# A change to a kernel

A Trainium2 kernel in Tile. Each change is traced through the code before it is run; then its result is given, and at the end why.

## The inputs

From the reference program:

~~~python
D_MODEL = 4096
BATCH = 1
SEQ = 256
DEPTH = 1
PLE_DIM = 256
EPS = 1e-6
NEG_INF = -1e30
MLA_HEADS = 16
Q_LORA = 1024
KV_LORA = 512
QK_NOPE = 128
QK_ROPE = 64
V_HEAD = 128
MLA_WIDTH = MLA_HEADS * V_HEAD
ROPE_THETA = 10000.0
Q_BLOCK = 128
DIL_HEADS = 16
DIL_HEAD_DIM = 128
DIL_WIDTH = DIL_HEADS * DIL_HEAD_DIM
DIL_PATTERNS = ((128, 1), (512, 4), (2048, 16))
ALIBI_MAX_BIAS = 8.0
MIX_WIDTH = MLA_WIDTH + DIL_WIDTH
IN_SPLITS = (Q_LORA, KV_LORA, QK_ROPE, MLA_WIDTH, DIL_WIDTH, DIL_WIDTH, DIL_WIDTH, DIL_WIDTH)
IN_WIDTH = sum(IN_SPLITS)
kernel_name = 'hybrid_mla_dilated_encoder_layer'
_drawn_inputs = setup_inputs
def setup_inputs(seed: int = 0) -> dict:
    key = jax.random.key(seed)
    ks = jax.random.split(key, 16)
    def dense(k, shape):
        return jax.random.normal(k, shape, jnp.float32) * shape[-2] ** -0.5
    def gain(k, shape):
        return 1.0 + 0.1 * jax.random.normal(k, shape, jnp.float32)
    return {
        'x': jax.random.normal(ks[0], (BATCH, SEQ, D_MODEL), jnp.float32),
        'p': jax.random.normal(ks[1], (DEPTH, BATCH, SEQ, PLE_DIM), jnp.float32),
        'positions': jnp.broadcast_to(jnp.arange(SEQ, dtype=jnp.int32)[None, :], (BATCH, SEQ)),
        'g_mix': gain(ks[2], (DEPTH, D_MODEL)),
        'w_in': dense(ks[3], (DEPTH, D_MODEL, IN_WIDTH)),
        'g_q_latent': gain(ks[4], (DEPTH, Q_LORA)),
        'w_uq': dense(ks[5], (DEPTH, Q_LORA, MLA_HEADS * (QK_NOPE + QK_ROPE))),
        'g_kv_latent': gain(ks[6], (DEPTH, KV_LORA)),
        'w_ukv': dense(ks[7], (DEPTH, KV_LORA, MLA_HEADS * (QK_NOPE + V_HEAD))),
        'g_out_mla': gain(ks[8], (DEPTH, MLA_WIDTH)),
        'g_out_dil': gain(ks[9], (DEPTH, DIL_WIDTH)),
        'w_out': dense(ks[10], (DEPTH, MIX_WIDTH, D_MODEL)),
        'w_ple': dense(ks[11], (DEPTH, PLE_DIM, D_MODEL)),
        'g_ple': gain(ks[12], (DEPTH, D_MODEL)),
        'w_ple_gate': dense(ks[13], (DEPTH, D_MODEL, D_MODEL)),
        'g_final': gain(ks[14], (D_MODEL,)),
    }
def setup_inputs(seed=0):
    import zlib
    import numpy as np
    out = dict(_drawn_inputs(seed))
    spreads = {}
    factors = {'g_ple': 3.513}
    for name, (base, spread) in spreads.items():
        noise = np.random.default_rng([zlib.crc32(name.encode()), seed]).standard_normal(out[name].shape)
        drawn = base * np.exp(spread * noise) if base else spread * noise
        out[name] = jnp.asarray(drawn.astype(out[name].dtype))
    for name, factor in factors.items():
        out[name] = (out[name] * factor).astype(out[name].dtype)
    return out
~~~

## The kernel

This version passes the check below. Parts that the changes do not touch are left out, as marked.

~~~python
import math
from contextlib import ExitStack
import numpy as np
import concourse.bass as bass
import concourse.tile as tile
from concourse import mybir
from concourse.masks import make_identity
from concourse._compat import with_exitstack
F32 = mybir.dt.float32
F32R = mybir.dt.float32r
I32 = mybir.dt.int32
AF = mybir.ActivationFunctionType
ALU = mybir.AluOpType
AX = mybir.AxisListType
P = 128
S = 256
NT = S // P
DM = 4096
HEADS = 16
Q_LORA, KV_LORA, NOPE, ROPE, HD = 1024, 512, 128, 64, 128
# ... lines 21 to 25 left out
OFF_GA = Q_LORA + KV_LORA + ROPE
# ... lines 27 to 36 left out
    both = np.stack([dist, n]).reshape(2, NT, P, S).transpose(2, 0, 1, 3)
# ... lines 38 to 44 left out
    rest, out = 2 * Fraction(int(digits), 10 ** (len(digits) - 1)), []
    for _ in range(n):
# ... lines 47 to 52 left out
class Chunk:
    def __init__(self, src, nk, n, lhs, banks, done, needs=lambda j: (), per=2, ts=(0, 1), keep=None):
        self.src, self.nk, self.n, self.lhs, self.banks = src, nk, n, lhs, banks
        self.done, self.needs, self.per, self.ts, self.keep = done, needs, per, ts, keep
        self.ps = None
@with_exitstack
def encoder_layer(ctx: ExitStack, tc: tile.TileContext, x, p, positions, g_mix, w_in, g_q_latent, w_uq,
# ... lines 60 to 63 left out
    w_in, w_uq, w_ukv, w_out, w_ple, w_ple_gate = (w[0] for w in (w_in, w_uq, w_ukv, w_out, w_ple, w_ple_gate))
    cp = ctx.enter_context(tc.tile_pool(name="cp", bufs=1))
    wp = ctx.enter_context(tc.tile_pool(name="wp", bufs=3))
    sp = ctx.enter_context(tc.tile_pool(name="sp", bufs=1))
    pp = ctx.enter_context(tc.tile_pool(name="pp", bufs=1, space=bass.MemoryType.PSUM))
    ctx.enter_context(tc.manual_schedule())
    names = {}
    def slot(tag, shape, dtype=F32):
        names[tag] = names.get(tag, 0) + 1
        return sp.tile([P, *shape], dtype, tag=tag, name=f"{tag}_{names[tag]}")
    def bank(tag, shape, bufs=1):
# ... lines 75 to 77 left out
    def turn_bank(shape):
        turns.append(turns.pop(0))
        return bank(turns[-1], shape)
    def plain(t):
        return t.bitcast(F32)
    def split(hi, lo, src, scale=None):
        if scale is None:
            nc.scalar.activation(hi, src, AF.Copy)
            nc.vector.tensor_tensor(lo, src, plain(hi), op=ALU.subtract)
        else:
            nc.scalar.activation(hi, src, AF.Copy, scale=scale)
            nc.vector.scalar_tensor_tensor(lo, src, scale, plain(hi), op0=ALU.mult, op1=ALU.subtract)
# ... lines 90 to 98 left out
        nc.tensor.matmul(ps, ah, bh, start=start, stop=False)
        nc.tensor.matmul(ps, ah, bl, start=False, stop=False)
        nc.tensor.matmul(ps, al, bh, start=False, stop=stop)
    ident = cp.tile([P, P], F32, name="ident")
# ... lines 103 to 105 left out
    st = cp.tile([P, 128], F32, name="st")
# ... lines 107 to 116 left out
    G, at = {"mix": gT[:, :32]}, 0
    for key, g, n in rows:
        nc.gpsimd.dma_start(gains[at:at + n, 1, :], g[0].rearrange("(k p) -> k p", p=P))
        G[key] = gT[:, 32 + at:32 + at + n]
# ... lines 121 to 127 left out
    def turn_gains(i, at, n):
        tp = turn_bank([2 * S])
# ... lines 130 to 171 left out
        nc.gpsimd.tensor_tensor(dst, dst, tmp, op=ALU.add)
# ... lines 173 to 180 left out
        for _ in range(3):
# ... lines 182 to 185 left out
    flags, urgent, waiting, running = set(), [], [], []
    ticks = [0, -9]
    def spawn(task):
        urgent.append(task)
    def advance():
        ticks[0] += 1
        if waiting and len(running) < 5 and ticks[0] - ticks[1] >= waiting[0][2] and waiting[0][0] <= flags:
            running.append(waiting.pop(0)[1])
# ... lines 194 to 198 left out
    xT = [[slot(f"A{half}{i}", [8, S], F32R) for half in "hl"] for i in range(4)]
    xs, sq = {}, stat(NT * 8).rearrange("p (t c) -> p t c", t=NT)
    junk = cp.tile([P, 512], F32, name="junk")
# ... lines 202 to 222 left out
    def x_bank(b):
        tp = turn_bank([2, S])
        x_turn(b, (tp[:, 0], tp[:, 1]))
        kts = slice(2 * b, 2 * b + 2)
        at = slice(2 * b % 8, 2 * b % 8 + 2)
        split_rows(*(q[:, at] for q in xT[b // 4]), tp, G["mix"][:, kts])
        x_square(b)
    rx, rxq, rxh = stat(NT), stat(NT), stat(NT)
# ... lines 231 to 235 left out
        nc.vector.tensor_scalar(rxh, rx, 0.5, None, op0=ALU.mult)
    def lhs_x(kt):
# ... lines 238 to 241 left out
    T7 = {}
    sums = stat(NT * 6).rearrange("p (c t) -> p c t", t=NT)
    def turn_c(bs):
        for b in bs:
            tp = turn_bank([2, S])
# ... lines 247 to 251 left out
            key, o = ("q", 2 * b) if b < 4 else ("kv", 2 * b - 8)
            split_rows(*(q[:, o:o + 2] for q in cT[key]), tp, G[key][:, o:o + 2])
            yield
    def done_a(i):
        def task(ps):
            if i == 0:
# ... lines 258 to 261 left out
                kv = slot("B6", [2, 4, S], F32R)
                cT["q"], cT["kv"] = (qh, ql), (kv[:, 0], kv[:, 1])
            for t in range(NT):
                dst = c_tok[t][:, 400 * i:400 * (i + 1)]
# ... lines 266 to 295 left out
    def latents():
        kpe = slot("T6", [2, NT, 2, ROPE])
        for t in range(NT):
            for d in range(2):
                nc.gpsimd.tensor_copy(kpe[:, 1, t, d], c_tok[t][:, Q_LORA + KV_LORA:OFF_GA])
        rk = slot("T5", [NT, 2, ROPE])
        rotate(rk, kpe[:, 1], kpe[:, 0], 2)
        pe = slot("T7", [4, S], F32R)
        T7["pe"] = pe
        for _ in range(3):
            yield
        tp = turn_bank([2, S])
        for t in range(NT):
            nc.tensor.transpose(tp[:, 0, t * P:(t + 1) * P], rk[:, t].rearrange("p d r -> p (d r)"), ident)
        yield
        split(pe[:, 0], pe[:, 1], tp[:, 0])
        flags.add("kpe")
    ya = [None, None]
    E = {}
    def attend(h, q_src, k_src, pe, v, y, dil):
        tp = turn_bank([4, P])
# ... lines 317 to 322 stand in the diff
        if dil:
            flags.add(("read", h))
        yield
        s = bank("s", [NT, S])
        for t in range(NT):
            a = tuple(qk[:, i, t * P:(t + 1) * P] for i in range(2))
            b = tuple(qk[:, i, S:] for i in range(2))
            mm(s[:, t], a, b, True, pe is None)
            if pe is not None:
# ... lines 332 to 337 stand in the diff
        nmax, l, rl = E["s"][:, i, 0], E["s"][:, i, 1], E["s"][:, i, 2]
        if not dil:
            nc.vector.tensor_reduce(nmax, s, axis=AX.X, op=ALU.max, negate=True)
            for t in range(NT):
                nc.scalar.activation(e[:, t], s[:, t], AF.Exp, bias=nmax[:, t:t + 1], accum_out=l[:, t:t + 1])
        else:
            flat = "p a b -> p (a b)"
            nc.vector.scalar_tensor_tensor(e.rearrange(flat), E["d"][:, 0].rearrange(flat), -SLOPES[h],
                                           s.rearrange(flat), op0=ALU.mult, op1=ALU.add)
            nc.vector.tensor_reduce(nmax, e, axis=AX.X, op=ALU.max, negate=True)
# ... lines 348 to 364 left out
        tp = turn_bank([NT, S])
# ... lines 366 to 386 left out
    def by_token(a):
        return a.rearrange("p (t c) -> p t c", t=NT)
    def y_rows(y, h):
        return y[h // 8][:, h % 8]
    pairs = {}
    def done_uq(i):
        def task(ps):
            q = slot("T5", [NT, 2, NOPE + ROPE])
            kq = slot("T6", [1024])
            pairs[i] = {"q": q, "kq": kq}
            for t in range(NT):
                nc.scalar.activation(q[:, t].rearrange("p h c -> p (h c)"), ps[t], AF.Copy, scale=rqs[:, t:t + 1])
            both = kq[:, 512:].rearrange("p (t h d r) -> p t h d r", t=NT, h=2, d=2)
            rotate(both[:, :, :, 0], q[:, :, :, NOPE:], both[:, :, :, 1], 2)
            yield
            yield
            nc.scalar.activation(both[:, :, :, 1], both[:, :, :, 0], AF.Copy)
            yield
            tp = turn_bank([2, S])
            for h in range(2):
                for t in range(NT):
# ... lines 408 to 413 stand in the diff
            pairs[i]["pe"] = pe
            flags.add(("uq", i))
        return task
    def done_uk(i):
        def task(ps):
            if i == 0:
                E["t"] = slot("T4", [2, NT, S])
                E["s"] = stat(2 * 3 * NT).rearrange("p (i a t) -> p i a t", i=2, a=3)
                for j in range(2):
                    ya[j] = slot(f"B{2 + j}", [8, S])
# ... lines 424 to 426 left out
            for t in range(NT):
                kv = ps[t].rearrange("p (h a d) -> p h a d", h=2, a=2)
                sc = rkv[:, t:t + 1]
                nc.vector.tensor_scalar(k[:, t], kv[:, :, 0], sc, None, op0=ALU.mult)
                split(v[:, 0, t], v[:, 1, t], kv[:, :, 1], sc)
            for hh in range(2):
                h = 2 * i + hh
                waiting.append(({("uq", i)}, attend(
# ... lines 435 to 437 left out
                    (lambda hh=hh: pr["pe"][:, hh], tuple(T7["pe"][:, j] for j in range(2))),
                    lambda kt, hh=hh: tuple(v[:, j, kt, hh] for j in range(2)),
                    y_rows(ya, h), False), 2))
            yield
        return task
    def lhs_c(key):
        return lambda kt: (cT[key][0][:, kt], cT[key][1][:, kt])
    us, yT = {}, {}
    ry = {0: stat(NT), 1: stat(NT)}
    def y_stats(dil):
        while not all(("head", dil, h) in flags for h in range(HEADS)):
            yield
        yield
        tp = turn_bank([2 * S])
        for t in range(NT):
            nc.tensor.matmul(tp[:, t:t + 1], acc[:, t * P:(t + 1) * P], ones, start=True, stop=True)
        yield
        yield from rsqrt_mean(ry[dil], tp[:, :NT], WIDTH)
# ... lines 456 to 461 stand in the diff
            for t in range(NT):
# ... lines 463 to 504 stand in the diff
            while not all(("head", 1, h) in flags for h in range(HEADS if c else HEADS // 2)):
                yield
            both = slot(tag, [2, 4, S], F32R)
            yT[c] = [both[:, 0], both[:, 1]]
            for b in range(2):
                at = slice(4 * (c % 2) + 2 * b, 4 * (c % 2) + 2 * b + 2)
                split(*(q[:, 2 * b:2 * b + 2] for q in yT[c]), ya[c // 2][:, at])
                yield
            flags.add(("yT", 0, c))
    D = {}
    D_TAGS = {("q", 0): ("B5",), ("k", 0): ("B7a", "B7b"), ("v", 0): ("B0",),
              ("q", 1): ("B6",), ("k", 1): ("B4",), ("v", 1): ("B1",)}
    def d_cols(key, h):
        return D[key, h // 8][h // 4 % 2][:, :, h % 4 * HD:(h % 4 + 1) * HD]
    def yb_rows(h):
        return d_cols("q", h)
    def d_mid(key, blk):
        def task():
# ... lines 523 to 525 left out
            else:
                both = slot(tags[0], [2, NT, 512])
# ... lines 528 to 534 left out
            def add(h, t, m, old):
                nc.vector.scalar_tensor_tensor(d[h][:, t], ps[m], sc[t], old, op0=ALU.mult, op1=ALU.add)
# ... lines 537 to 546 left out
    def d_done(key, blk):
        def task():
            d = D[key]
            sc = [(rxq if key[0] == "q" else rx)[:, t:t + 1] for t in range(NT)]
            for m, t, h in (("M2", 0, 0), ("X", 1, 1), ("M3", 0, 1), ("M4", 1, 0)):
                nc.vector.scalar_tensor_tensor(d[h][:, t], blk.ps[m], sc[t], d[h][:, t], op0=ALU.mult, op1=ALU.add)
            if key == ("v", 1):
                E["t"] = slot("T4", [2, NT, S])
                for h in range(HEADS):
                    waiting.append((set(), attend(
                        h, lambda t, h=h: d_cols("q", h)[:, t], lambda t, h=h: d_cols("k", h)[:, t], None,
                        d_cols("v", h), yb_rows(h), True), 2 + h % 2))
                spawn(y_stats(1))
                spawn(split_ya())
            yield
        return task
# ... lines 563 to 578 left out
    def x1_turn(c):
        hi, lo = x1_piece(c)
        for b in range(2):
            tp = turn_bank([2, S])
# ... lines 583 to 588 left out
            split_rows(hi[:, 2 * b:2 * b + 2], lo[:, 2 * b:2 * b + 2], tp, G["ple"][:, kts])
        flags.add(("x1T", c))
        if c == 7:
            tot = stat(NT)
            nc.vector.tensor_reduce(tot, ss1, axis=AX.X, op=ALU.add)
            yield from rsqrt_mean(r1h, tot, DM)
            nc.vector.tensor_scalar(r1h, r1h, 0.5, None, op0=ALU.mult)
            flags.add("r1")
    def done_o(c):
        def task(ps):
            for t in range(NT):
                nc.vector.tensor_tensor(x1[c][:, t], ps[t], x1[c][:, t], op=ALU.add)
                nc.scalar.activation(junk, x1[c][:, t], AF.Square, accum_out=ss1[:, t, c:c + 1])
            yield
            yield from x1_turn(c)
        return task
    WP = ["wp"] * 3
# ... lines 606 to 622 stand in the diff
                self.ps[m] = bank(self.tags[m], [Q])
            self.left[m] -= 1
            mm(self.ps[m], a, b, first, self.left[m] == 0)
        def load(self, kt):
            r = wp.tile([P, 2, Q], F32, tag="raw", name=f"raw_{kt}", bufs=RAW)
            nc.sync.dma_start(r.rearrange("p a b -> p (a b)"), self.w[kt * P:(kt + 1) * P, :])
            return r
        def plain_step(self, kt):
            box = []
            def run(hi, lo):
                a = [tuple(q[:, t * P:(t + 1) * P] for q in self.lhs(kt)) for t in range(NT)]
                for m, t, h in (("M2", 0, 0), ("X", 1, 1), ("M3", 0, 1), ("M4", 1, 0)):
                    self.product(m, a[t], (hi[:, h], lo[:, h]))
            def both(hi, lo):
                split(hi, lo, box[0])
            return [Step(lambda: box.append(self.load(kt)), both, run, self.needs(kt), 1)]
        def fast_steps(self, j):
# ... lines 640 to 642 left out
            S = lambda n: (lambda: self.sums[j][n])
            def sub(dst, a, b):
                nc.vector.tensor_tensor(dst, a, b, op=ALU.subtract)
            def split1(hi, lo):
                if isinstance(self.tmp, tuple):
                    T.extend(slot(b, [2, Q]) for b in self.tmp)
                else:
                    both = slot(self.tmp, [4, Q])
                    T.extend((both[:, :2], both[:, 2:]))
                sub(T[0][:, 0], r[0][:, 1], r[0][:, 0])
                sub(T[0][:, 1], r[0][:, 1], r[1][:, 1])
                split(hi[:, 0], lo[:, 0], r[0][:, 0])
            def split2(hi, lo):
                nc.scalar.activation(hi, r[1], AF.Copy)
                sub(T[1][:, 0], r[1][:, 1], T[0][:, 0])
                sub(T[1][:, 1], r[1][:, 0], T[1][:, 0])
                nc.vector.tensor_tensor(lo, r[1], plain(hi), op=ALU.subtract)
            def run(*which):
                def go(hi, lo):
# ... lines 662 to 681 stand in the diff
                two(ALU.subtract, u[:, 1], u[:, 0], a[:, 0])
                two(ALU.subtract, u[:, 2], a[:, 1], a[:, 0])
                two(ALU.subtract, u[:, 3], a[:, 2], u[:, 1])
                yield
                d = dst(j)
                split(d[:, 0], d[:, 1], u)
                out[j] = [(d[:, 0, i], d[:, 1, i]) for i in range(4)]
                flags.add((name, j))
# ... lines 690 to 705 stand in the diff
            ps, u = blk.ps, slot("Q0", [Q])
            x11, x21, x12, x22 = (x1[2 * k + h][:, t] for h in range(2) for t in range(NT))
            def add(d, a, b):
                nc.vector.tensor_tensor(d, a, b, op=ALU.add)
            nc.scalar.activation(u, ps["M1"], AF.Copy)
            add(x11, x11, ps["M1"])
            add(u, u, ps["M6"])
            add(x12, x12, ps["M5"])
            add(x12, x12, u)
            yield
            add(u, u, ps["M7"])
            add(x22, x22, ps["M5"])
            add(x21, x21, u)
            add(x22, x22, u)
            yield
        return task
    def out_done(k, blk):
        def task():
            quarters = ((0, 0, "M2"), (1, 1, "X"), (0, 1, "M3"), (1, 0, "M4"))
            for t, h, m in quarters:
                xc = x1[2 * k + h][:, t]
                nc.vector.tensor_tensor(xc, xc, blk.ps[m], op=ALU.add)
            yield
            turns_ = [x1_turn(2 * k + h) for h in range(2)]
            for h in range(2):
                for t in range(NT):
                    c = 2 * k + h
                    nc.scalar.activation(junk, x1[c][:, t], AF.Square, accum_out=ss1[:, t, c:c + 1])
                yield from turns_[h]
        return task
    pT, ple, gF, U = [], {}, [], []
# ... lines 737 to 740 left out
    def z_dst(j):
# ... lines 742 to 745 left out
        elif j in (1, 3):
            both = slot(f"B{2 + j // 2}", [2, 2, 4, P], F32R)
            zs[j], zs[j + 1] = both[:, 0], both[:, 1]
        elif j == 5:
            zs[5] = slot("B7a", [2, 4, P], F32R)
            rest = slot("T6", [2, Q])
            P4[1, 0], P4[1, 1] = rest[:, 0], rest[:, 1]
        return zs[j]
    def lhs_x1(kt):
        return tuple(q[:, kt % 8] for q in x1T[kt // 8])
    x1_s = {}
    def x1_sums():
# ... lines 758 to 764 left out
    def wide_ple(k):
        ps = {}
        def step(kt):
            box = []
            def load():
                box.append(wp.tile([P, 2, Q], F32, tag="raw", name=f"raw_e{kt}", bufs=RAW))
# ... lines 771 to 787 left out
    def wide_mid(k, blk):
        def task():
            e = blk.e = slot("B1", [4, Q])
            ps = blk.ps
            nc.scalar.activation(e[:, 0], ps["M1"], AF.Copy)
            for d, a, b in ((3, 0, "M6"), (1, 3, "M5"), (2, 3, "M7"), (3, 2, "M5")):
                nc.vector.tensor_tensor(e[:, d], e[:, a], ps[b], op=ALU.add)
            flags.add(("mid", k))
            yield
        return task
    def wide_done(k, blk):
        def task():
            e, ps = blk.e, blk.ps
            quarters = ((0, 0, 0, "M2"), (3, 1, 1, "X"), (1, 0, 1, "M3"), (2, 1, 0, "M4"))
            for i, t, h, m in quarters:
                nc.vector.tensor_tensor(e[:, i], e[:, i], ps[m], op=ALU.add)
            yield
            for n in range(6):
                for i, t, h, m in quarters[n:n + 1]:
                    nc.scalar.activation(e[:, i], e[:, i], AF.Tanh, scale=r1h[:, t:t + 1])
                for i, t, h, m in quarters[n - 1:n] if n else ():
                    u, xc = e[:, i], x1[2 * k + h][:, t]
                    nc.vector.scalar_tensor_tensor(u, u, 1.0, P4[t, h], op0=ALU.add, op1=ALU.mult)
                    nc.vector.tensor_tensor(xc, u, xc, op=ALU.add)
                for i, t, h, m in quarters[n - 2:n - 1] if n > 1 else ():
                    xc = x1[2 * k + h][:, t]
                    nc.scalar.activation(e[:, i], xc, AF.Square, accum_out=ss2[:, t, 2 * k + h:2 * k + h + 1])
                yield
        return task
    def load_p():
# ... lines 818 to 822 left out
        tp = turn_bank([2, S])
# ... lines 824 to 831 left out
    def done_p(c):
        def task(ps):
            ple[c] = ps
            yield
# ... lines 836 to 840 left out
    def done_g(c, ts=(0, 1)):
        lo, n = blocks[c]
        def task(ps):
# ... lines 844 to 884 left out
        for _ in range(3):
# ... lines 886 to 902 left out
    M = ("m0", "m1"), ("m2", "m3")
    turn = [0]
    def banks():
        turn[0] ^= 1
        return M[turn[0]]
    steps = []
    def add(ch, lo=0, hi=None):
        steps.extend((ch, j) for j in range(lo, ch.nk // ch.per if hi is None else hi))
    def cols(w, lo, n):
        return w[:, lo:lo + n]
    def from_x(lo, n, done):
# ... lines 914 to 952 stand in the diff
    def only(*tags):
# ... lines 954 to 976 stand in the diff
            hook(len(steps) + 8, lambda: spawn(y_sums()))
# ... lines 978 to 991 stand in the diff
            hook(len(steps) + 6, lambda: spawn(x1_sums()))
            hook(len(steps) + 11, lambda: spawn(load_p()))
        add(Chunk(cols(w_out, 512 * c, 512), 32, 512, lhs_y, ("m2", "m3") if c == 6 else ("m0", "m1"), done_o(c), need_y))
    kept = [("B1",), ("B4",), ("B5",), ("B6",), ("B7a", "T6")]
    stay = []
    def embed(c, lo, n, tags):
# ... lines 998 to 1005 stand in the diff
    hooks[wide_end + 2] = lambda: (load_g(0), load_g(1), spawn(late_gains()))
    tail_banks = {6: (("m0", "m1"), ("t0", "t1")), 7: (("m2", "o"), ("s", "m3")), 8: (("m0", "m1"), ("t0", "t1"))}
    for c, (lo, n) in enumerate(blocks):
        if c < 2 * WIDE:
            continue
        w, per = cols(w_ple_gate, lo, n), 1024 // n
        small = embed(c, lo, n, tail_banks[c][1])
        def gate(done, **k):
            return Chunk(w, 32, n, lhs_x1, tail_banks[c][0], done,
                         lambda j, per=per: [("x1T", kt // 4) for kt in range(per * j, per * (j + 1))], per=per, **k)
# ... lines 1016 to 1019 left out
            add(small)
            add(g, half)
        else:
            add(small)
            for t in range(NT):
                add(gate(done_g(c, (t,)), ts=(t,), keep=(stay, t == 0)))
    raw, halves = {}, {}
# ... lines 1027 to 1033 stand in the diff
            self.frees = 0 if kept_before else 1
            self.own = kept_before or ch.keep and j < len(kept)
        def fetch(self):
            ch, j, i = self.ch, self.j, self.i
            raw[i] = wp.tile([P, ch.per, ch.n], F32, tag="raw", name=f"raw{i}", bufs=RAW)
            w = ch.per * P
            for k in range(ch.per) if i == 0 else (slice(None),):
                src = ch.src[w * j:w * (j + 1), :].rearrange("(k p) n -> p k n", p=P)
                nc.sync.dma_start(raw[i][:, k], src[:, k])
        def halves(self):
            ch, j = self.ch, self.j
            if ch.keep and not ch.keep[1]:
                return ch.keep[0][j]
            if ch.keep and j < len(kept):
                if len(kept[j]) == 2:
                    return tuple(slot(b, [ch.per, ch.n], F32R) for b in kept[j])
                both = slot(kept[j][0], [2, ch.per, ch.n], F32R)
                return both[:, 0], both[:, 1]
            return None
        def split(self, hi, lo):
            ch, i = self.ch, self.i
            if ch.keep and not ch.keep[1]:
                return
            r = raw.pop(i)
            for k in range(ch.per) if i == 0 else (slice(None),):
                if i == 0:
                    split(*lhs_x(k), first[k], G["mix"][:, k:k + 1])
                split(hi[:, k], lo[:, k], r[:, k])
            if ch.keep:
                ch.keep[0].append((hi, lo))
        def run(self, hi, lo):
            ch, j = self.ch, self.j
            if j == 0:
                ch.ps = [bank(b, [512]) for b in ch.banks]
            for k in range(ch.per):
                kt = ch.per * j + k
                a = ch.lhs(kt)
                for t in ch.ts:
                    mm(ch.ps[t][:, :ch.n], tuple(q[:, t * P:(t + 1) * P] for q in a), (hi[:, k], lo[:, k]),
                       kt == 0, kt == ch.nk - 1)
            if ch.per * (j + 1) == ch.nk:
# ... lines 1075 to 1092 stand in the diff
        if isinstance(tag, tuple):
            return tuple(slot(q, shape, F32R) for q in tag)
        both = slot(tag, [2, *shape], F32R)
        return both[:, 0], both[:, 1]
    ran = [-1]
    fetched, held, converted = [0], [0], [0]
    def fetch(upto):
        while fetched[0] < min(upto, len(steps)):
            st = steps[fetched[0]]
            n = 0 if st.load is None else 2 if isinstance(st.load, tuple) else 1
            if held[0] + n > RAW:
                return
            if n:
                for f in st.load if n == 2 else (st.load,):
# ... lines 1107 to 1109 left out
    def convert(upto):
        while converted[0] < min(upto, len(steps)):
# ... lines 1112 to 1114 left out
            st = steps[i]
# ... lines 1116 to 1136 left out
        for _ in range(n):
            nc.tensor.matmul(w, warm[:, :P], warm[:, :512], start=True, stop=True)
    warm_up(WARM[0])
    for _ in turn_gains(0, 0, 32):
# ... lines 1141 to 1145 left out
    for i, step in enumerate(steps):
# ... lines 1147 to 1150 left out
        lead = i + AHEAD + (3 if len(step.ring) > 3 else max(0, min(3, i - (len(steps) - 25))))
# ... lines 1152 to 1163 left out
        while not all(f in flags for f in step.needs):
# ... lines 1165 to 1168 left out
        ran[0] = i
# ... lines 1170 to 1177 left out
    while urgent or running or waiting:
# ... lines 1179 to 1181 left out
def kernel(**inputs):
# ... lines 1183 to 1186 left out
    for name, a in [(n, np.ascontiguousarray(inputs[n])) for n in _INS] + list(constants().items()):
        arrays[f"in_{name}_dram"] = a
        args.append(nc.dram_tensor(f"in_{name}_dram", a.shape, mybir.dt.from_np(a.dtype), kind="ExternalInput").ap())
# ... lines 1190 to 1194 left out
~~~

## The check

Each version is built for the chip and then run in the instruction-level simulator with its race detector on. The run must end, and the outputs must be finite and agree with the reference within bounds. A version can fail by a data race, a semaphore race, a deadlock, NaN or inf, wrong values, a read of memory that it has not written, or a refusal by the build. The simulator fills memory that was never written with NaN and refuses most reads of bytes that still belong to an earlier tile. Tile gives a tile its slot at its first write; tiles of one tag take their slots in the order in which the code first writes them, while other ready work may be reordered; a deadlock over slots is found when the kernel is built. The race detector takes semaphore waits and drains, with what follows from them, as order. Queue order serves between TensorE's matmuls and transposes, except in the row-tile case below; on another engine it does not order a compute instruction's write after an earlier compute instruction's read, whatever the distance. It also counts as data races, when nothing orders them, two engines on one PSUM bank and 32-partition quadrant, reads included; two matmuls from different row tiles of one tiling mode into one bank and quadrant; and two Pool instructions in which different Q7 cores both read or both write the same 16 partitions, the cores being counted from each operand's start partition. A wait on an engine's compute instruction covers its earlier compute instructions. Most reads of SBUF or PSUM bytes last written under another tensor's name are refused, padding included.

## Change 1, to the kernel above

~~~diff
--- before.py
+++ after.py
@@ -317,6 +317,7 @@
         for t in range(NT):
             nc.tensor.transpose(tp[:, t], q_src(t), ident)
             nc.tensor.transpose(tp[:, NT + t], k_src(t), ident)
+        flags.add(("took", dil, h))
         yield
         qk = slot(f"T{h % 2}", [2, 4 * P], F32R)
         split(qk[:, 0], qk[:, 1], tp.rearrange("p a b -> p (a b)"))
@@ -332,6 +333,7 @@
                 both = pe[0]()[:, t * P:(t + 1) * P]
                 nc.tensor.matmul(s[:, t], both, pe[1][0], start=False, stop=False)
                 nc.tensor.matmul(s[:, t], both, pe[1][1], start=False, stop=True)
+        flags.add(("scored", dil, h))
         yield
         i = h % 2
         e = E["t"][:, i]
@@ -408,6 +410,8 @@
                     nc.tensor.transpose(tp[:, h, t * P:(t + 1) * P], both[:, t, h].rearrange("p d r -> p (d r)"),
                                         ident)
             yield
+            while i and not all(("scored", 0, 2 * i - 1 - n) in flags for n in range(2)):
+                yield
             pe = slot("Q0", [2, S], F32R)
             nc.scalar.activation(pe, tp, AF.Copy)
             nc.vector.tensor_tensor(pe[ROPE:], tp[ROPE:], plain(pe[ROPE:]), op=ALU.subtract)
@@ -456,6 +460,44 @@
         nc.vector.tensor_tensor(ry[dil], ry[dil], rxh, op=ALU.mult)
         flags.add(("ry", dil))
     U_TAGS = ("B7a", "B7b", "T5", "T6"), ("T7", "B7a", "B7b", "T4")
+    def gate_rest(dil, c, u):
+        while ("ry", dil) not in flags or (c and ("turned", dil, c - 1) not in flags):
+            yield
+        yield
+        for t in range(NT):
+            nc.scalar.activation(u[:, t], u[:, t], AF.Copy, scale=ry[dil][:, t:t + 1])
+        yield
+        yield
+        for b in range(2):
+            w = u[:, :, S * b:S * (b + 1)]
+            tp = turn_bank([2, S])
+            for k in range(2):
+                for t in range(NT):
+                    nc.tensor.transpose(tp[:, k, t * P:(t + 1) * P], w[:, t, k * P:(k + 1) * P], ident)
+            if b:
+                flags.add(("turned", dil, c))
+            yield
+            for k in range(2):
+                h = 4 * c + 2 * b + k
+                g = G["ob" if dil else "oa"][:, h:h + 1]
+                y = yb_rows(h) if dil else by_token(y_rows(ya, h))
+                nc.vector.scalar_tensor_tensor(by_token(w[:, k]) if dil else y, y, g, by_token(tp[:, k]),
+                                               op0=ALU.mult, op1=ALU.mult)
+        if not dil:
+            flags.add(("gated", c))
+            return
+        while (("yT", 0, 3) if c == 0 else ("yT", 1, 1)) not in flags and c != 1:
+            yield
+        if c == 2:
+            yt = [slot(b, [4, S], F32R) for b in ("B7a", "T6")]
+        else:
+            both = slot({0: "B3", 1: "B5", 3: "B6"}[c], [2, 4, S], F32R)
+            yt = [both[:, 0], both[:, 1]]
+        yT[4 + c] = yt
+        for b in range(2):
+            yield
+            split(*(q[:, 2 * b:2 * b + 2] for q in yt), u[:, :, S * b:S * (b + 1)])
+        flags.add(("yT", 1, c))
     def done_gate(dil, c):
         def task(ps):
             u = slot(U_TAGS[dil][c], [NT, 512])
@@ -463,42 +505,41 @@
                 nc.scalar.activation(u[:, t], ps[t], AF.Tanh, scale=rxh[:, t:t + 1])
                 nc.vector.scalar_tensor_tensor(u[:, t], u[:, t], 1.0, ps[t], op0=ALU.add, op1=ALU.mult)
                 yield
-            while ("ry", dil) not in flags or (c and ("turned", dil, c - 1) not in flags):
-                yield
-            yield
-            for t in range(NT):
-                nc.scalar.activation(u[:, t], u[:, t], AF.Copy, scale=ry[dil][:, t:t + 1])
-            yield
-            for b in range(2):
-                w = u[:, :, S * b:S * (b + 1)]
-                tp = turn_bank([2, S])
-                for k in range(2):
-                    for t in range(NT):
-                        nc.tensor.transpose(tp[:, k, t * P:(t + 1) * P], w[:, t, k * P:(k + 1) * P], ident)
-                if b:
-                    flags.add(("turned", dil, c))
-                yield
-                for k in range(2):
-                    h = 4 * c + 2 * b + k
-                    g = G["ob" if dil else "oa"][:, h:h + 1]
-                    y = yb_rows(h) if dil else by_token(y_rows(ya, h))
-                    nc.vector.scalar_tensor_tensor(by_token(w[:, k]) if dil else y, y, g, by_token(tp[:, k]),
-                                                   op0=ALU.mult, op1=ALU.mult)
-            if not dil:
-                flags.add(("gated", c))
-                return
-            while (("yT", 0, 3) if c == 0 else ("yT", 1, 1)) not in flags and c != 1:
-                yield
-            if c == 2:
-                yt = [slot(b, [4, S], F32R) for b in ("B7a", "T6")]
+            yield from gate_rest(dil, c, u)
+        return task
+    QUARTERS = (0, 0, "M2"), (1, 1, "X"), (0, 1, "M3"), (1, 0, "M4")
+    def gate_mid(tags, blk):
+        def task():
+            if len(tags) == 2:
+                e = [slot(b, [NT, Q]) for b in tags]
             else:
-                both = slot({0: "B3", 1: "B5", 3: "B6"}[c], [2, 4, S], F32R)
-                yt = [both[:, 0], both[:, 1]]
-            yT[4 + c] = yt
-            for b in range(2):
-                yield
-                split(*(q[:, 2 * b:2 * b + 2] for q in yt), u[:, :, S * b:S * (b + 1)])
-            flags.add(("yT", 1, c))
+                both = slot(tags[0], [2, NT, Q])
+                e = [both[:, 0], both[:, 1]]
+            blk.e, ps = e, blk.ps
+            nc.scalar.activation(e[0][:, 0], ps["M1"], AF.Copy)
+            for d, a, b in (((1, 1), (0, 0), "M6"), ((1, 0), (1, 1), "M5"), ((0, 1), (1, 1), "M7"),
+                            ((1, 1), (0, 1), "M5")):
+                nc.vector.tensor_tensor(e[d[0]][:, d[1]], e[a[0]][:, a[1]], ps[b], op=ALU.add)
+            flags.add(("mid", blk.key))
+            yield
+        return task
+    def gate_done(dil, c, blk, temps):
+        def task():
+            e, ps = blk.e, blk.ps
+            for t, h, m in QUARTERS:
+                nc.vector.tensor_tensor(e[h][:, t], e[h][:, t], ps[m], op=ALU.add)
+            yield
+            w = temps()
+            for h in range(3):
+                for t in range(NT):
+                    if h:
+                        nc.vector.scalar_tensor_tensor(e[h - 1][:, t], w[t], 1.0, e[h - 1][:, t], op0=ALU.add,
+                                                       op1=ALU.mult)
+                    if h < 2:
+                        nc.scalar.activation(w[t], e[h][:, t], AF.Tanh, scale=rxh[:, t:t + 1])
+                yield
+            for h in range(2):
+                spawn(gate_rest(dil, c + h, e[h]))
         return task
     def split_ya():
         for c, tag in enumerate(("B0", "B1", "B2", "B4")):
@@ -606,17 +647,17 @@
     class Step:
         def __init__(self, load, split, run, needs=(), frees=0):
             self.load, self.split, self.run, self.needs, self.frees, self.after = load, split, run, needs, frees, None
-            self.ring = WP
+            self.ring, self.ring_id = WP, None
     Q = 512
     class Block:
         NAMES = "M2", "X", "M3", "M4", "M1", "M5", "M6", "M7"
         def __init__(self, w, lhs, sums, name, order, needs, tags, tmp, ring):
             self.w, self.lhs, self.sums, self.name, self.needs, self.tmp = w, lhs, sums, name, needs, tmp
             self.ring, self.tags = ring, dict(zip(self.NAMES, tags))
-            self.ps, self.left = {}, {}
-            for kind, _ in order:
-                for m in ("M1", "M5", "M7", "M6", "M4", "M2", "M3") if kind == "fast" else ("M2", "X", "M3", "M4"):
-                    self.left[m] = self.left.get(m, 0) + (1 if kind == "fast" else 2)
+            self.ps, self.left, self.fast_needs = {}, {}, []
+            n = order.count("f") // 4
+            for m in self.NAMES:
+                self.left[m] = {"M2": 32 - n, "X": 32 - 2 * n, "M3": 32 - n, "M4": 32 - n}.get(m, n)
         def product(self, m, a, b):
             first = m not in self.ps
             if first:
@@ -662,20 +703,26 @@
                     for i, (m, a) in enumerate(which):
                         self.product(m, a(), (hi[:, i], lo[:, i]))
                 return go
-            needs = [*self.needs(2 * j), *self.needs(2 * j + 1), (self.name, j)]
+            needs = [*self.needs(2 * j), *self.needs(2 * j + 1), (self.name, j), *self.fast_needs]
             return [
                 Step(tuple(lambda k=k: r.append(self.load(k)) for k in (2 * j, 2 * j + 1)), split1, run(("M1", A11)), needs, 1),
                 Step(None, split2, run(("M2", A12), ("M3", S(3))), needs, 1),
                 Step(None, lambda hi, lo: split(hi, lo, T[0]), run(("M5", S(0)), ("M7", S(2))), needs, 0),
                 Step(None, lambda hi, lo: split(hi, lo, T[1]), run(("M6", S(1)), ("M4", A22)), needs, 0),
             ]
-    def add_sums(n, pair, dst, tmp, name, out):
+    def add_sums(n, pair, dst, tmp, name, out, free=lambda j: True):
         def task():
             def two(op, d, a, b):
                 nc.vector.tensor_tensor(d, a, b, op=op)
-            w = slot(tmp, [2, 8, P])
+            if isinstance(tmp, tuple):
+                w = [slot(b, [8, P]) for b in tmp]
+            else:
+                both = slot(tmp, [2, 8, P])
+                w = [both[:, 0], both[:, 1]]
             for j in range(n):
-                a, u = w[:, j % 2, :4], w[:, j % 2, 4:]
+                while not free(j):
+                    yield
+                a, u = w[j % 2][:, :4], w[j % 2][:, 4:]
                 hi, lo = (q.rearrange("p k (t c) -> p (k t) c", t=NT) for q in pair(j))
                 two(ALU.add, a, plain(hi), plain(lo))
                 two(ALU.add, u[:, 0], a[:, 1], a[:, 3])
@@ -690,16 +737,16 @@
                 yield
         return task()
     y_s, zy = {}, {}
-    WIDE_O, FAST_O = 3, 6
+    WIDE_O, FAST_O = 3, 8
     def zy_dst(j):
         if j % 2 == 0:
-            both = slot(("Ah0", "Al0", "Ah1")[j // 2], [2, 2, 4, P], F32R)
+            both = slot(("Ah0", "Al0", "Ah1", "Al1")[j // 2], [2, 2, 4, P], F32R)
             zy[j], zy[j + 1] = both[:, 0], both[:, 1]
         return zy[j]
     def y_sums():
         while not all(("yT", 0, c) in flags for c in range(FAST_O // 2)):
             yield
-        yield from add_sums(FAST_O, lambda j: [q[:, 2 * (j % 2):2 * (j % 2) + 2] for q in yT[j // 2]], zy_dst, "Al1",
+        yield from add_sums(FAST_O, lambda j: [q[:, 2 * (j % 2):2 * (j % 2) + 2] for q in yT[j // 2]], zy_dst, ("T2", "T3"),
                             "y_sums", y_s)
     def out_mid(k, blk):
         def task():
@@ -914,39 +961,43 @@
         return Chunk(cols(w_in, lo, n), 32, n, lhs_x, banks(), done)
     for i in range(4):
         add(from_x(400 * i, 400, done_a(i)))
-    add(from_x(OFF_GA, 512, done_gate(0, 0)))
-    ga1 = from_x(OFF_GA + 512, 512, done_gate(0, 1))
-    other = banks()
-    for i in range(8):
-        add(ga1, 2 * i, 2 * i + 1)
-        add(Chunk(cols(w_uq, 384 * i, 384), 8, 384, lhs_c("q"), other, done_uq(i), lambda j: ["latents"]))
-        add(ga1, 2 * i + 1, 2 * i + 2)
-        add(Chunk(cols(w_ukv, 512 * i, 512), 4, 512, lhs_c("kv"), other, done_uk(i), lambda j: ["latents"]))
-    for c in (2, 3):
-        add(from_x(OFF_GA + 512 * c, 512, done_gate(0, c)))
     hooks = {}
     EVEN, ODD = ("m0", "m1", "s", "o", "m2", "m3", "t0", "t1"), ("m2", "m3", "t0", "t1", "m0", "m1", "s", "o")
     LAST = "m2", "m3", "s", "o", "m0", "m1", "t0", "t1"
-    def mix(shape):
-        n = shape.count("S")
-        fast, plain_ = iter(range(n)), iter(range(n, 16))
-        return [("ple", 0) if x == "e" else ("fast", next(fast)) if x == "S" else ("plain", next(plain_)) for x in shape]
+    FAST_COST, PLAIN_COST, PLAIN_TIME = (1.8, 2.3, 1.15, 1.15), 1.15, 2.73
+    FAST_TIME = 0.69, 1.37, 1.37, 1.37
+    def spread(n, lead, trail, extra=()):
+        rest = 32 - 2 * n - lead - trail
+        order, debt, k = ["c"] * lead, 0.0, 0
+        rate = (n * sum(FAST_COST) + rest * PLAIN_COST) / (n * sum(FAST_TIME) + rest * PLAIN_TIME)
+        while k < 4 * n or rest:
+            if k < 4 * n and (debt <= 0 or not rest):
+                order.append("f")
+                debt += FAST_COST[k % 4] - rate * FAST_TIME[k % 4]
+                k += 1
+            else:
+                order.append("c")
+                rest -= 1
+                debt += PLAIN_COST - rate * PLAIN_TIME
+        order += ["c"] * trail
+        for at in extra:
+            order.insert(at, "e")
+        return order
     def lay(blk, order, mid, done, ple=None):
-        last = max(i for i, o in enumerate(order) if o[0] == "fast")
-        for i, (kind, j) in enumerate(order):
-            if kind == "fast":
-                new = blk.fast_steps(j)
-            elif kind == "ple":
-                new = ple
-            else:
-                new = [x for kt in (2 * j, 2 * j + 1) for x in blk.plain_step(kt)]
+        last = max(i for i, o in enumerate(order) if o == "f")
+        n = order.count("f") // 4
+        fast = (x for j in range(n) for x in blk.fast_steps(j))
+        plain_ = (x for kt in range(2 * n, 32) for x in blk.plain_step(kt))
+        for i, kind in enumerate(order):
+            new = {"f": lambda: [next(fast)], "c": lambda: [next(plain_)], "e": lambda: ple}[kind]()
             if i == last:
                 new[-1].after = mid
             if i == len(order) - 1:
                 new[-1].after = done
             for x in new:
-                x.ring = blk.ring
+                x.ring, x.ring_id = blk.ring, blk
             steps.extend(new)
+        return len(steps) - len(order) + last
     def hook(at, f):
         assert at not in hooks
         hooks[at] = f
@@ -954,23 +1005,76 @@
         def go():
             turns[:] = tags
         return go
-    x_s = {}
-    z_tags = "T0", "T1", "T2", "T3", "T4", "T7"
+    x_s, FAST_X = {}, 8
+    X_BANKS = "m0", "m1", "m2", "m3", "s", "o", "t0", "t1"
+    Y_BANKS = "s", "o", "t0", "t1", "m0", "m1", "m2", "m3"
+    z_tags = "T0", "T1", "T2", "T3", "T4", "T7", "T5", "T6"
+    z0_tags = "B2", "B3", "T0"
+    def x_pair(j):
+        return [q[:, 2 * (j % 4):2 * (j % 4) + 2] for q in xT[j // 4]]
+    early_z = {}
+    def z0_dst(j):
+        if j % 2 == 0 and j < 4:
+            both = slot(("B2", "B3")[j // 2], [2, 2, 4, P], F32R)
+            early_z[j], early_z[j + 1] = both[:, 0], both[:, 1]
+        elif j >= 4:
+            early_z[j] = slot(("T0", "T1")[j - 4], [2, 4, P], F32R)
+        return early_z[j]
+    x_s0 = {}
     def x_sums():
-        while ("ry", 0) not in flags:
-            yield
-        yield from add_sums(6, lambda j: [q[:, 2 * (j % 4):2 * (j % 4) + 2] for q in xT[j // 4]],
-                            lambda j: slot(z_tags[j], [2, 4, P], F32R), "B0", "x_sums", x_s)
-    hook(64 + 16 + 64, lambda: spawn(y_stats(0)))
-    hook(64 + 16 + 64 + 12, lambda: spawn(x_sums()))
-    gated_rings = {("T4", "T7"): ("mid", ("k", 1)), "Al1": ("y_sums", FAST_O - 1)}
+        while not all(("head", 0, h) in flags for h in range(HEADS)):
+            yield
+        yield from add_sums(FAST_X, x_pair, lambda j: slot(z_tags[j], [2, 4, P], F32R), "B0", "x_sums", x_s)
+    allowed = {}
+    def until(blk, tag, step):
+        allowed[tag, blk] = lambda i: i < step
+    def after(blk, tag, flag):
+        allowed[tag, blk] = lambda i: flag in flags
+    def between(blk, tag, since, step):
+        allowed[tag, blk] = lambda i: ran[0] >= since and i < step
+    def halves_of(tag):
+        both = slot(tag, [NT, Q])
+        return [both[:, t] for t in range(NT)]
+    FAST_GA = 6
+    hook(20, lambda: spawn(add_sums(FAST_GA, x_pair, z0_dst, ("T2", "T3"), "x_sums0", x_s0)))
+    hook(49, only("m2", "m3"))
+    order = spread(FAST_GA, 10, 4)
+    blk = Block(cols(w_in, OFF_GA, 1024), lhs_x, x_s0, "x_sums0", order, lambda kt: (), Y_BANKS, ("T2", "T3"),
+                WP + [("B7a", "B7b"), ("T4", "T5")])
+    blk.key, blk.fast_needs = "ga0", ["latents", "kpe"]
+    mid_step = lay(blk, order, gate_mid(("B7a", "B7b"), blk), gate_done(0, 0, blk, lambda: halves_of("B3")))
+    until(blk, ("B7a", "B7b"), mid_step)
+    between(blk, ("T4", "T5"), 70, mid_step)
+    hook(len(steps), only("t0", "t1"))
+    for i in range(8):
+        add(Chunk(cols(w_uq, 384 * i, 384), 8, 384, lhs_c("q"), ("m0", "m1"), done_uq(i),
+                  lambda j, i=i: ["latents"] + [("took", 0, 2 * i - 1 - n) for n in range(2) if i and j == 3]))
+        add(Chunk(cols(w_ukv, 512 * i, 512), 4, 512, lhs_c("kv"), ("m2", "m3"), done_uk(i), lambda j: ["latents"]))
+    hook(len(steps) - 1, lambda: (spawn(y_stats(0)), spawn(x_sums())))
+    order = spread(6, 12, 2)
+    blk = Block(cols(w_in, OFF_GA + 1024, 1024), lhs_x, x_s, "x_sums", order, lambda kt: (), X_BANKS, "B4",
+                WP + ["B5", "B6", "B0"])
+    blk.key, blk.fast_needs = "ga1", [("gated", 1)]
+    ga1_start = len(steps)
+    mid_step = lay(blk, order, gate_mid(("B6",), blk), gate_done(0, 2, blk, lambda: [junk, slot("Q0", [Q])]))
+    between(blk, "B5", ga1_start - 1, len(steps))
+    between(blk, "B6", ga1_start - 1, mid_step)
+    after(blk, "B0", ("x_sums", FAST_X - 1))
+    hook(len(steps), only("m0", "m1", "m2", "m3"))
     for n, key in enumerate((key, i) for i in range(2) for key in "qkv"):
         off = {"q": OFF_Q, "k": OFF_K, "v": OFF_V}[key[0]] + 1024 * key[1]
-        order = mix("CCCCSCSCSCSCSCSC" if n < 5 else "CCCCCSCCSCCSCCSC")
-        ring = (["B4", "B6"], ["B4", "B6"], ["B4", "B6"], ["B4", "B1"], ["B1"], [("T4", "T7")])[n]
-        blk = Block(w_in[:, off:off + 1024], lhs_x, x_s, "x_sums", order, lambda kt: (), (EVEN, ODD)[n % 2],
-                    "B1" if n < 3 else ("T5", "T6"), WP + ring)
-        lay(blk, order, d_mid(key, blk), d_done(key, blk))
+        order = spread((6, 8, 8, 8, 8, 4)[n], (7, 4, 4, 4, 4, 8)[n], 2)
+        ring = (["B4", "B6", "B0"], ["B4", "B6", "B0"], ["B4", "B6", "B0"], ["B4", "B6"], ["B4"], [("T4", "T7"), "B1"])[n]
+        blk = Block(w_in[:, off:off + 1024], lhs_x, x_s, "x_sums", order, lambda kt: (), (Y_BANKS, X_BANKS)[n % 2],
+                    "B1" if n < 5 else ("T5", "T6"), WP + ring)
+        mid_step = lay(blk, order, d_mid(key, blk), d_done(key, blk))
+        if n == 0:
+            blk.fast_needs = [("gated", 3)]
+            after(blk, "B6", ("gated", 3))
+        if n >= 2:
+            until(blk, ("B0", "B6", "B4", "B1")[n - 2], mid_step)
+        if n == 5:
+            after(blk, ("T4", "T7"), ("mid", ("k", 1)))
     beside = [len(steps), len(steps) + 64]
     for c in range(4):
         if c == 3:
@@ -978,14 +1082,20 @@
         ch = from_x(OFF_GB + 512 * c, 512, done_gate(1, c))
         ch.banks = M[c % 2]
         add(ch)
+    first_out = len(steps) - 1
     for k in range(WIDE_O):
-        hook(len(steps), only(*(("t0", "t1"), ("m0", "m1"), ("m2", "m3"))[k]))
+        hook(len(steps), only(*(("t0", "t1"), ("m0", "m1", "s", "o"), ("m2", "m3", "t0", "t1"))[k]))
         for h in range(2):
             hook(len(steps) + 4 + h, lambda c=2 * k + h: load_res(c))
-        order = mix(("CCCCCCSCSCSCSCCC", "CCCSCSCSCSCSCSCC", "CCCSCCSCCSCCSCCC")[k])
+        order = spread(*((4, 8, 4), (8, 5, 4), (4, 4, 4))[k])
         blk = Block(w_out[:, 1024 * k:1024 * (k + 1)], lhs_y, y_s, "y_sums", order, lambda kt: need_y(kt // 2),
-                    (EVEN, ODD)[k % 2], "Al2" if k < 2 else "Al1", WP + (["Ah2", "Al1"] if k < 2 else [("B7b", "T7")]))
+                    (EVEN, ODD)[k % 2], "Al2" if k < 2 else "Al1", WP + (["Ah3", "Al3", "Ah2"], ["Ah2"], ["Ah1", ("B7b", "T7")])[k])
         lay(blk, order, out_mid(k, blk), out_done(k, blk))
+        end = len(steps) - 1
+        for tag in (("Ah3", "Al3"), ("Ah2",), ("Ah1",))[k]:
+            between(blk, tag, first_out if k == 0 else 0, end)
+        if k == 2:
+            after(blk, ("B7b", "T7"), ("yT", 1, 3))
     for c in (6, 7):
         hook(len(steps), lambda c=c: (load_res(c), only("t0", "t1")()))
         if c == 7:
@@ -998,8 +1108,8 @@
         return Chunk(cols(w_ple, lo, n), 2, n, lambda kt: (pT[0][:, 0, kt], pT[0][:, 1, kt]), tags, done_p(c),
                      lambda j: ["pT"])
     for k in range(WIDE):
-        order = mix("CCCSCSCSCSCSCSCeC")
-        blk = Block(w_ple_gate[:, 1024 * k:1024 * (k + 1)], lhs_x1, x1_s, "x1_sums", [o for o in order if o[0] != "ple"],
+        order = spread(6, 6, 4, (-2,))
+        blk = Block(w_ple_gate[:, 1024 * k:1024 * (k + 1)], lhs_x1, x1_s, "x1_sums", order,
                     lambda kt: [("x1T", kt // 4)], LAST, "B6", WP + ["B4", "B5"])
         lay(blk, order, wide_mid(k, blk), wide_done(k, blk), wide_ple(k))
     wide_end = len(steps)
@@ -1027,7 +1137,7 @@
     RAW, AHEAD, START = 4, 2, 20
     class Old(Step):
         def __init__(self, i, ch, j):
-            self.i, self.ch, self.j, self.ring = i, ch, j, WP
+            self.i, self.ch, self.j, self.ring, self.ring_id = i, ch, j, WP, None
             self.needs, self.after = ch.needs(j), None
             kept_before = ch.keep and not ch.keep[1]
             self.load = None if kept_before else self.fetch
@@ -1075,18 +1185,17 @@
                 self.after = lambda: ch.done([q[:, :ch.n] for q in ch.ps])
     steps = [Old(i, *x) if isinstance(x, tuple) else x for i, x in enumerate(steps)]
     RING = 3
-    at, users = [0], {}
+    users = {}
     def tiles(i, st):
-        ring = st.ring
-        n = at[0] % len(ring)
-        if ring[n] in gated_rings and gated_rings[ring[n]] not in flags:
-            n = 0
-        tag = ring[n]
-        seen = users.setdefault(tag, [])
-        if len(seen) >= (RING if tag == "wp" else 1) and seen[-RING if tag == "wp" else -1] > ran[0]:
+        def last(tag):
+            seen = users.get(tag, ())
+            deep = RING if tag == "wp" else 1
+            return seen[-deep] if len(seen) >= deep else -1
+        open_ = [tag for tag in dict.fromkeys(st.ring) if allowed.get((tag, st.ring_id), lambda i: True)(i)]
+        tag = min(open_, key=last)
+        if last(tag) > ran[0]:
             return None
-        at[0] = (n + 1) % len(ring)
-        seen.append(i)
+        users.setdefault(tag, []).append(i)
         shape = [st.ch.per, st.ch.n] if isinstance(st, Old) else [2, 512]
         if tag == "wp":
             return tuple(wp.tile([P, *shape], F32R, tag=q, name=f"{q}{i}", bufs=RING) for q in ("hi", "lo"))
~~~

### Trace

1. The hunks in order.
 - `attend` adds flags `took` and `scored`. `done_uq` waits for `scored` before `slot("Q0")`.
 - `gate_rest` holds the old tail of `done_gate`, and the dil 0 gates move to `gate_mid`/`gate_done` (tags B7a, B7b, B3, B6, `junk`, Q0).
 - `Block` gets `left` from a letter string and `fast_needs`, and each `Step` gets `ring_id`. `add_sums` takes a pair of temporaries.
 - `FAST_O` becomes 8 (Al1 added for sums, T2/T3 as temporaries).
 - Block ga0 replaces the first two gate chunks, and ga1 the other two. `spread` replaces `mix`. `FAST_X` is 8, adding T5 and T6.
 - Bank orders become `Y_BANKS` and `X_BANKS`, with hooks that set `turns`.
 - The output blocks and their rings change, and `tiles` picks the least recently used permitted tag.

2. Do the `left` counts still close each PSUM group? For n = 6, M2 gets one product per fast group (6) and one per plain kt (20), so 26 = 32 - 6. X gets 20 = 32 - 12. M1, M5, M6 and M7 get 6. `self.left[m] == 0` falls on the last product of each. For n = 8 they are 24, 16 and 8. The stop flags are right.

3. Does `spread` emit 4n fast letters in group order? `spread(6, 10, 4)` has rest = 32 - 12 - 14 = 6, so 10 + 24 + 6 + 4 = 44 steps. `fast` yields 24 steps and `plain_` 20, which agrees. For the D block n = 5, `spread(4, 8, 2)` has 8 + 16 + 14 + 2 = 40, and 16 + 24 = 40. `extra=(-2,)` inserts one `e` for `wide_ple`. For an order without `e`, `lay` returns old length + last, since len(order) steps were added. Sound.

4. Is the Strassen-style arithmetic of `gate_mid` the one used elsewhere? e[0][0] = M1; (1,1) = M1 + M6; (1,0) = (1,1) + M5; (0,1) = (1,1) + M7; (1,1) = (0,1) + M5. With h first and t second this gives t0h1 = M1+M6+M5, t1h0 = M1+M6+M7 and t1h1 = M1+M6+M7+M5. `wide_mid` builds e3, e1, e2, e3 in the same way, with e1 at t0h1 and e2 at t1h0. The values agree. One PSUM input per Vector instruction also holds.

5. Tanh in `gate_done`: for h = 0, w[t] = tanh(e[0]); at h = 1 the multiply for e[0] reads w[t] before the activation rewrites it; at h = 2 e[1] is finished. `junk` and Q0 are both [P, 512]. `Q0` was last the `pe` tile, and all heads are scored before ga1's `done`. Closed.

6. `pe` in Q0: pair i waits for heads 2i-1 and 2i-2, which are the readers of pair i-1. `pairs[i]["pe"]` is set afterwards and `("uq", i)` gates the heads. Step j = 3 of uq i waits for `took` of the same two heads, so T5 and T6 are not retaken with their transposes still to be emitted. `waiting` for those heads came from `done_uk(i-1)`, emitted earlier. No cycle here.

7. Is ga0's ring tag (T4, T5) in the way of `latents`? It opens once `ran[0] >= 70`; `latents` writes `rk` in T5. If `rk` came after a ring tile, its transposes would precede the freeing matmul on the tensor queue. The tick at which `latents` runs depends on omitted lines, so this stays open and is not used alone.

8. D rings. B0 closes at v0's mid, B6 at q1's, B4 at k1's and B1 at v1's, which match `D_TAGS`. T4/T7 open after `("mid", ("k", 1))`, when sums 4 and 5 are used up; v1 uses only sums 0 to 3 (T0 to T3) and its temporaries T5/T6 held sums 6 and 7, last used by k1. B5 as ring ends with ga1. These lifetimes close.

9. Turn banks, hook by hook. At 49: m2, m3, while chunk 3 accumulates in m0, m1. ga0's plain products use s, o, t0, t1, and its fast ones m0 to m3 wait for `latents` and `kpe`. At the uq chunks: t0, t1, with m0 to m3 for chunks and s, o for heads. ga1's plain products use m0 to m3, its fast ones s, o, t0, t1 wait for `("gated", 1)`. After ga1: `only("m0", "m1", "m2", "m3")`; (q, 0) uses s, o, t0, t1, and its fast m banks wait for `("gated", 3)`. No transposing task runs in the rest of the D blocks.

10. What sets `turns` for the second attention? After v1, `d_done` puts 16 `attend` tasks in `waiting`, each starting with `tp = turn_bank([4, P])`. The next printed steps are the gate chunks, with `ch.banks = M[c % 2]`: c = 0 in m0, m1; c = 1 in m2, m3; c = 2 in m0, m1. The next printed `only` is `hook(len(steps), only(*(("t0", "t1"), ...)[k]))` at k = 0, which comes 64 steps later. `d_done`, `attend`, `turn_bank` and `y_stats` reset nothing. So `turns` is still m0 to m3.

11. Following that. At j = 0 chunk c = 0 opens `ch.ps = [bank("m0"), bank("m1")]`, and accumulates for 16 steps with stop at kt = 31. Heads start every two or three ticks beside it, each taking at least one turn bank, and four turns in a row visit m0 and m1. Such a `tp` is a new tile of tag m0 with one slot. Its first write, `nc.tensor.transpose(tp[:, t], q_src(t), ident)`, must wait until the chunk's tile is released, which needs the chunk's later matmuls and `done_gate`'s reads. Those matmuls are emitted after the transpose on TensorE, and `tc.manual_schedule()` makes each engine issue its instructions in the order written. The transpose waits on a later matmul of its own queue: a cycle over a slot, found at build.

12. Does an earlier state rescue it? Before the change no printed hook touched `turns` before the output blocks, so the initial list served the second attention. Now the ga1 hook overwrites it. The main loop's omitted lines use `beside`, whose effect is not visible; no printed line resets the list.

13. Output blocks: `FAST_O` = 8 reads yT[0] to yT[3], and `y_sums` waits for `("yT", 0, c)` for c in 0 to 3. Al1 is no longer a ring tag before its sums are used. T2/T3 follow the D sums. Nothing fails earlier than step 11.

14. Weighing: arithmetic, counts and most lifetimes close. The turn list left on m0 to m3 while gate chunks accumulate there is met on every schedule unless an omitted line resets it; the T5 order of step 7 would fail in the same way. The forecast is a deadlock over PSUM slots found when the kernel is built.

Verdict before the run: it deadlocks (chance of passing: 42 in 100).

### Result

The version deadlocked.

~~~text
DeadlockException: Deadlock detected!
Tile m0_14_5071 (needed by I-5072, InstMatmult from kernel.py::476) is waiting for a slot of tag 'm0' of pool 'pp' (bufs=1); all of that tag's slots are held by m0_13_5064.
Tile raw_4_5147 (needed by I-5148, InstDMACopy from kernel.py::669) is waiting for a slot of tag 'raw' of pool 'wp' (bufs=4); all of that tag's slots are held by raw_21_5062, raw_22_5095, raw_2_5040, raw_3_5042.
Tile hi213_5088 (needed by I-5093, InstActivation from kernel.py::85) is waiting for a slot of tag 'hi' of pool 'wp' (bufs=3); all of that tag's slots are held by hi208_5003, hi209_5019, hi211_5058.
If the tiles on a line above must be live at the same time, raise bufs= for their tag or give some of them another tag.
  line 1300, in kernel: with tile.TileContext(nc) as tc:
~~~

## Trying a fix

Line 476 is the transpose in `gate_rest`. Its first turn for dil 0, c = 2 takes m0: tile m0_14, blocked by m0_13. Counting m0 gives two opening chunks, ga0's M1, eight uq chunks, ga1's M2, then M1 of ("q", 0) as thirteenth. M1 closes only with that block's last fast group, queued behind the blocked transpose. The hi and raw lines follow from it. `blk.fast_needs = [("gated", 3)]` should hold M1 back, but stands after `lay`, which has already built every step's `needs`. So step 9's wait does not exist. It must be set before `lay`, as for ga0 and ga1. The turns left on m0 to m3 would next meet the dil 1 gate chunks, as steps 10 and 11 say; t0, t1 must return once gate 3 is turned.

~~~diff
--- before.py
+++ after.py
@@ -1068,8 +1068,10 @@
         blk = Block(w_in[:, off:off + 1024], lhs_x, x_s, "x_sums", order, lambda kt: (), (Y_BANKS, X_BANKS)[n % 2],
                     "B1" if n < 5 else ("T5", "T6"), WP + ring)
-        mid_step = lay(blk, order, d_mid(key, blk), d_done(key, blk))
         if n == 0:
             blk.fast_needs = [("gated", 3)]
             after(blk, "B6", ("gated", 3))
+        if n == 1:
+            hook(len(steps), only("t0", "t1"))
+        mid_step = lay(blk, order, d_mid(key, blk), d_done(key, blk))
         if n >= 2:
             until(blk, ("B0", "B6", "B4", "B1")[n - 2], mid_step)
~~~

All four transposing turns of gates 2 and 3 are now emitted before ("q", 0) opens m0 to m3. The new hook has its own step, and ("v", 1) frees t0, t1, s and o at its mid, before the second attention. The risks are left-out loop lines and the first output block, whose M7 and M6 take t1 and t0 soon after gate 3 of dil 1 turns there; the tick estimate leaves a small margin. A pass is more likely than not. Chance of passing: 72 in 100.

The patched version passed the check.

The run confirms the two mends together; neither was tried alone, so the turn-list reset stays unproven by itself, and the patched version was not run on a chip. The patch cures the fault. It gives up only the overlap of ("q", 0)'s fast groups with the turns of gates 2 and 3, which the change meant to exclude. The count to thirteen assumes that no turn in left-out startup code took m0.

## Why change 1 failed

A block's `fast_needs` hold back a fast step only through that step's own `needs`. `fast_steps` copies `*self.fast_needs` when `lay` calls it, so a later assignment to the block reaches no step. This is the code's own evaluation order. The rule it breaks is the build's: there is one slot per bank tag, and the instructions that release the earlier tile must not themselves have to wait for the first write of the next tile.

Before the change no printed hook touched `turns` ahead of the output blocks. The dil 0 gates ran as chunks, and the turned banks were likely t0 and t1, so the first D block's plain and M1 banks were not turned.

The turn list carries a second rule: `only` lasts until the next hook that sets it, so it must be moved off a chunk's banks before transposing tasks turn beside that chunk.

On a chip. The build stops while the instructions are being ordered, so no program exists and nothing reaches a chip.

The trace in hindsight. The forecast of a deadlock held, but its cause was not the one met. Steps 10 and 11 decided it and place the cycle in the second attention; the message names the `gate_rest` transpose, much earlier.

Step 9 is false where it says "its fast m banks wait for `("gated", 3)`". That wait was what had to keep the block's fast groups off the banks in which gates 2 and 3 turn. Step 13, "Nothing fails earlier than step 11", falls with it.

The second fault, `turns` left on m0 to m3 beside the dilated gate chunks, was never reached by a run. The patched version mends it too, so its pass does not show that fault alone. Step 12 admitted left-out lines. Step 7 rested on them as well; the message lists no wait on T5, and the patched version passes with that ring tag unchanged.

To carry over. Where a guard is an attribute copied when steps are built, check that it is assigned before the building call; here compare each `fast_needs` line with its `lay` before crediting the wait that keeps transposes and accumulating groups off one bank.
